# A change to a kernel

A Trainium2 kernel in raw Bass. Each change is traced through the code before it is run; then its result is given, and at the end why.

## The inputs

From the reference program:

~~~python
D_MODEL = 1024
BATCH = 1
SEQ = 512
DEPTH = 2
DEC_BATCH = 8
DEC_SEQ = 1
PAST_LEN = 4096
PAGE_SIZE = 128
N_EVEN = (DEPTH + 1) // 2
N_ODD = DEPTH // 2
D_PLE = 256
D_FF = 4 * D_MODEL
RMS_EPS = 1e-6
GN_EPS = 1e-5
CHUNK = 128
A_HEADS = 8
A_HD = 64
A_W = A_HEADS * A_HD
A_DECAY_LORA = 64
A_AAA_LORA = 64
A_GATE_LORA = 128
A_SHIFT_W = 3 * A_W + A_DECAY_LORA + A_AAA_LORA + A_GATE_LORA
A_SPLITS = [A_W, 2 * A_W, 3 * A_W, 3 * A_W + A_DECAY_LORA, 3 * A_W + A_DECAY_LORA + A_AAA_LORA]
A_LN_EPS = 64e-5
B_HEADS = 4
B_HD = 128
B_W = B_HEADS * B_HD
B_CONV = 4
B_IN_W = 4 * B_W + 2 * B_HEADS
B_SPLITS = [B_W, 2 * B_W, 3 * B_W, 4 * B_W, 4 * B_W + B_HEADS]
MIX0_IN = A_SHIFT_W + B_IN_W
MIX0_OUT = A_W + B_W
C_HEADS = 4
C_DK = 256
C_DV = 512
C_OUT_W = C_HEADS * C_DV
C_IN_W = 2 * C_HEADS * C_DK + 2 * C_OUT_W
ROPE_BASE = 10000.0
kernel_name = 'rwkv7_mlstm_retention_hybrid_step'
~~~

The reference program's inputs, by name, type and shape:

~~~text
x_prompt: float32 [1, 512, 1024]
x_sample: float32 [8, 1, 1024]
state_rwkv_shift: float32 [1, 8, 1792]
state_rwkv_S: float32 [1, 8, 8, 64, 64]
state_mlstm_conv: float32 [1, 8, 3, 1024]
state_mlstm_C: float32 [1, 8, 4, 128, 128]
state_mlstm_n: float32 [1, 8, 4, 128]
state_mlstm_m: float32 [1, 8, 4]
state_ret_S: float32 [1, 8, 4, 256, 512]
p_prompt: float32 [2, 1, 512, 256]
p_sample: float32 [2, 8, 1, 256]
norm_g: float32 [2, 4, 1024]
ffn_up: float32 [2, 1024, 4096]
ffn_down: float32 [2, 4096, 1024]
ple_gate: float32 [2, 1024, 1024]
ple_proj: float32 [2, 256, 1024]
mix0_w_in: float32 [1, 1024, 3848]
rw_mu: float32 [1, 1792]
rw_w0: float32 [1, 512]
rw_w2: float32 [1, 64, 512]
rw_a0: float32 [1, 512]
rw_a2: float32 [1, 64, 512]
rw_g2: float32 [1, 128, 512]
rw_kk: float32 [1, 512]
rw_ka: float32 [1, 512]
rw_rk: float32 [1, 8, 64]
rw_ln: float32 [1, 512]
ml_conv_w: float32 [1, 4, 1024]
ml_conv_b: float32 [1, 1024]
ml_i_bias: float32 [1, 4]
ml_f_bias: float32 [1, 4]
ml_gn: float32 [1, 512]
mix0_w_out: float32 [1, 1024, 1024]
ret_w_in: float32 [1, 1024, 6144]
ret_gn: float32 [1, 2048]
ret_w_out: float32 [1, 2048, 1024]
~~~

## The kernel

This version passes the check below. Parts that the changes do not touch are left out, as marked.

~~~python
from contextlib import ExitStack
from itertools import zip_longest
import numpy as np
import concourse.bass as bass
from concourse import mybir
F32 = mybir.dt.float32
F32R = mybir.dt.float32r
ALU = mybir.AluOpType
ACT = mybir.ActivationFunctionType
P = 128
D = 1024
KD = D // P
TP = 512
# ... lines 14 to 19 stand in the diff
KP = PLE // P
L = 128
# ... lines 22 to 26 left out
NA = 14
NB = 16
# ... lines 29 to 35 left out
    at, out = 0, {}
# ... lines 37 to 52 left out
        at, n = CON[name]
# ... lines 54 to 95 left out
    def __init__(self, sem, names, base=0):
        self.sem, self.names, self.base, self.at_now = sem, names, base, 0
    def at(self, name, it=0):
# ... lines 99 to 120 left out
HH = KF // 2
FFN0 = ["up0a", "down0a", "up0b", "down0b"]
FFN1 = ["up1a", "down1a", "up1b", "down1b"]
SPLIT = ["in0"] + FFN0 + ["gate0", "qkv", "g", "out1"] + FFN1 + ["gate1"]
GEMMS, RING, _s, _t, _r = {}, {}, 0, 0, 0
# ... lines 126 to 130 left out
    GEMMS[_name] = (_s, _t, _slabs, _tiles, _per)
# ... lines 132 to 134 left out
CHUNKS = {n: sum(4 * GEMMS[m][2] for m in SPLIT[:k]) for k, n in enumerate(SPLIT)}
FFN_CHUNKS = [CHUNKS["up0a"], CHUNKS["up1a"]]
# ... lines 137 to 145 left out
A_ORDER = [12, 13, 4, 5, 6, 7, 0, 1, 2, 3, 8, 9, 10, 11]
PIECES = 24
MX_ROUNDS = 48
def program(nc, stop=None, **dram):
    with ExitStack() as ctx:
        def sb(name, n):
            return ctx.enter_context(nc.sbuf_tensor(name, [P, n], F32))
        def sem(name):
            return ctx.enter_context(nc.semaphore(name))
# ... lines 155 to 160 stand in the diff
                return first.enter_context(nc.sbuf_tensor(name, [P, n], F32))
# ... lines 162 to 164 left out
            big = sb1("big", KF * T)
# ... lines 166 to 173 stand in the diff
        vrows, pick = vrows[:, :], pick[:, :]
        wh_t, wl_t = sbr("w_high", 2 * CHUNK), sbr("w_low", 2 * CHUNK)
        ps = ctx.enter_context(nc.psum_tensor("ps", [P, 8, 512], F32))
        def tiles(t, n=KD, w=T):
# ... lines 178 to 184 stand in the diff
        ub = big[:, NA * (T + 1):NA * (T + 1) + NB * T].rearrange("p (k t) -> p k t", t=T)
        rb = rb_t[:, :]
        tail = Space([free[:, :]])
        sqr = [tail.take(T), tail.take(T)]
        ss = tail.take(T)
        rt = tail.take(T)
        tmp = [tail.take(T), tail.take(T)]
        pt = tail.take(KP, T)
        def C(name, i=0, n=None):
            a, w = CON[name]
            n = w if n is None else n
            return con[:, a + i:a + i + n]
        def V(name, i=0, n=1):
            a, _ = VEC[name]
# ... lines 199 to 211 stand in the diff
        s_rb = sem("rinv_ready")
        s_sq = sem("square_ready")
# ... lines 214 to 220 left out
        s_xl = sem("x_low_ready")
        s_gh, s_gl = sem("gate_x_high_ready"), sem("gate_x_low_ready")
# ... lines 223 to 235 left out
        def part(name, names_by_engine):
            return {k: Steps(sem(f"{name}_{k}"), v, int(k == "dve")) for k, v in names_by_engine.items()}
        def gemm(pe, name, nk, rhs, before=None):
            slab0, tile0, slabs, ntiles, per = GEMMS[name]
            def slab(i, s, count, waits):
                pe.wait_ge(s_w[s], 16 * (RING[name] // 2 + 1) + 16 * i)
                for mt in range(count):
                    pe.wait_ge(s_bank, (tile0 + s * per + mt + 1) + 2 * per * i)
                    par = (s * per + mt) % 2
                    for kt in range(nk):
                        if waits and s == 0 and mt == 0:
# ... lines 247 to 259 stand in the diff
            for kt in range(KD):
                pe.wait_ge(s_xg, 8 * n + kt + 1)
                for hf in range(2):
                    mm = pe.matmul(ps[:, 4 + hf, 0:HALF], C("mean_d"),
                                   hid[:, 24 + kt, hf * HALF:(hf + 1) * HALF], start=(kt == 0), stop=(kt == KD - 1))
                if kt == KD - 1:
                    mm.then_inc(s_st, 1)
                if beside and kt:
                    beside(kt - 1)
            if beside:
                beside(KD - 1)
# ... lines 271 to 277 left out
        def act_rms(act, r):
# ... lines 279 to 281 left out
            nc.scalar.activation(two(rt), ps[:, 4:6, 0:HALF], ACT.Sqrt, bias=RMS_EPS).then_inc(s_rt, 1)
        def dve_rinv(dve, r):
            dve.wait_ge(s_rt, r + 1)
            nc.vector.reciprocal(rb, rt).then_inc(s_rb, 1)
            dve.wait_ge(s_rb, r + 1)
        def act_prenorm(act, n, h, gain, ready, xg, ahead=None):
            for kt in range(KD):
# ... lines 289 to 291 left out
                nc.scalar.activation(xg[:, kt, :], h[:, kt, :], ACT.Copy, scale=V("norm_g", gain * 8 + kt))
                nc.scalar.activation(hid[:, 24 + kt, :], h[:, kt, :], ACT.Square).then_inc(s_xg, 1)
        def act_outproj(act, name, n, out, ahead=None):
            for mt in range(KD):
# ... lines 296 to 305 stand in the diff
                if mt == 0:
                    nc.gpsimd.tensor_copy(ss, sqr[0]).then_inc(s_ss, 1)
                else:
                    pool.wait_ge(s_ss, 7 * n + mt)
                    nc.gpsimd.tensor_tensor(ss, ss, sqr[mt % 2], ALU.add).then_inc(s_ss, 1)
        def dve_residual(dve, n, out, h, gain, split=None):
            def low(kt):
                lyr, g = split
                if g is None:
                    dve.wait_ge(s_gh, 8 * lyr + kt + 1)
                    nc.vector.tensor_tensor(hl[:, kt, :], h[:, kt, :], hh[:, 8 + kt, :].bitcast(F32),
                                            ALU.subtract).then_inc(s_gl, 1)
                    return
                dve.wait_ge(s_xg, 8 * (2 * lyr + 1) + kt + 1)
                nc.vector.scalar_tensor_tensor(xl[:, kt, :], h[:, kt, :], V("norm_g", g * 8 + kt),
                                               xh[:, kt, :].bitcast(F32), ALU.mult, ALU.subtract).then_inc(s_xl, 1)
            for kt in range(KD):
# ... lines 323 to 327 left out
                nc.vector.tensor_tensor(h[:, kt, :], h[:, kt, :], tmp[0], ALU.add).then_inc(s_h, 1)
# ... lines 329 to 332 left out
        ds = bass.ds
# ... lines 334 to 386 left out
        ready_d = [Steps(sem(f"chunk_factors_half{h}"), ["at", "bt", "kt", "rt"]) for h in range(2)]
# ... lines 388 to 428 left out
                    v.tensor_tensor(b.kt, uah(4, h, g), b.qq, ALU.mult).then_inc(*yd.step("kt"))
# ... lines 430 to 922 left out
        def pe_rwkv1(pe):
            def after(steps, name, it=0):
                pe.wait_ge(*steps.at(name, it))
            flat = lambda x: x.rearrange("p j t -> p (j t)")
# ... lines 927 to 1248 left out
        def pe_mlstm1(pe):
            def after(steps, name, it=0):
                pe.wait_ge(*steps.at(name, it))
            flat = lambda x: x.rearrange("p j t -> p (j t)")
# ... lines 1253 to 1304 left out
            pe.matmul(ps[:, 4, 0:32], C("mean128"), flat(ys), start=True, stop=True).then_inc(*np2.step("var"))
# ... lines 1306 to 1321 left out
        def dve_in0(dve):
            v = nc.vector
            v.memset(ua[:, :, 0:1], 0.0).then_inc(s_zc, 1)
            dve.wait_ge(s_zc, 1)
            dve.wait_ge(s_vec, 16)
            with dve.Fori(0, 2) as i:
                for m in range(4):
# ... lines 1329 to 1335 stand in the diff
                    o = acc[s]
                    v.tensor_scalar(o, u(0, T), w(3), vec[:, ds(VEC["cb"][0] + t, 1)], ALU.mult,
# ... lines 1338 to 1346 left out
            with dve.Fori(0, 2) as i:
# ... lines 1348 to 1354 stand in the diff
            hbuf[1][0:4, 3 * T:3 * T + TP]
        def dve_rows(dve):
# ... lines 1357 to 1362 left out
            v.tensor_tensor(two(ir), ps[0:4, 6:8, 0:HALF], two(rb[0:4]), ALU.mult).then_inc(*row_d.step("i"))
            after(row_d, "i")
            v.tensor_scalar(ir, ir, V("ib")[0:4], None, ALU.add).then_inc(*row_d.step("ib"))
            v.tensor_tensor(two(fr), ps[32:36, 6:8, 0:HALF], two(rb[32:36]), ALU.mult).then_inc(*row_d.step("f"))
# ... lines 1367 to 1432 left out
        def dve_tiles(dve):
# ... lines 1434 to 1437 left out
            def shift(m):
                a_ = A_ORDER[m]
                u, d = ua[:, a_, 1:], sqr[0]
                dve.wait_ge(s_bank, NB + m + 3)
                dve.wait_ge(s_shf, m + 1)
                v.tensor_tensor(d[:, 0:TP], ua[:, a_, 0:TP], ua[:, a_, 1:TP + 1], ALU.subtract)
                v.tensor_tensor(d[:, TP:], V("shift", NS * a_, NS), ua[:, a_, TP + 1:], ALU.subtract).then_inc(s_sub, 1)
                dve.wait_ge(s_sub, m + 1)
                dve.wait_ge(s_raw, 8 + m + 1)
# ... lines 1447 to 1453 stand in the diff
                if tasks:
                    do, m = tasks.pop(0)
                    do(m)
            in_tile_rounds(one_step(dve_rows(dve), dve_mlstm(dve), dve_mlstm1(dve)), first, last)
# ... lines 1458 to 1500 left out
        def act_tiles(act):
# ... lines 1502 to 1507 left out
            for k in range(12):
# ... lines 1509 to 1511 left out
                if k < 4:
                    a.activation(two(sig[:, j, :]), src, ACT.Sigmoid, bias=V("w0", j)).then_inc(s_lc, 1)
                elif k < 8:
                    a.activation(two(aa[:, j, :]), src, ACT.Sigmoid, bias=V("a0", j)).then_inc(s_lc, 1)
# ... lines 1516 to 1520 left out
                else:
                    a.activation(two(gg[:, j, :]), src, ACT.Copy).then_inc(s_lc, 1)
            act.wait_ge(s_out, MIXER_STORES)
            act.wait_ge(s_cso, 16)
        def pe_tiles(pe):
            pe.wait_ge(s_con, 16)
            pe.wait_ge(s_vec, 16)
            for kt in range(KD):
                for hf in range(2):
                    for x in (xh, xl):
                        mm = pe.matmul(ps[0:36, 6 + hf, 0:HALF], V("wif", 36 * kt, 36),
                                       x[:, kt, hf * HALF:(hf + 1) * HALF].bitcast(F32),
# ... lines 1533 to 1549 stand in the diff
            def last(r):
                for _ in range(plan[r] - (plan[r - 1] if r else 0)):
                    next(tiles_)
            in_tile_rounds(one_step(pe_rows(pe), pe_mlstm(pe), pe_mlstm1(pe)), lambda m: None, last)
# ... lines 1554 to 1556 left out
            pe.wait_ge(s_bank, NA + NB + 2)
            for k in range(12):
# ... lines 1559 to 1564 left out
                for hf in range(2):
                    cols = slice(1 + hf * HALF, 1 + hf * HALF + HALF)
# ... lines 1567 to 1615 left out
        t_q, c_q = GEMMS["qkv"][1], CHUNKS["qkv"]
        LEAD = 20
        STEPS = CH * NG
        B_K, B_V, B_O, B_S, B_Y = 2, 3, 4, 5, 7
        def hh_at(m):
            h, e = m // 4, m % 4
            return 8 * (e // 2) + 2 * h + e % 2
# ... lines 1623 to 1629 left out
        def dve_qkv(dve):
            v = nc.vector
            t0, base = GEMMS["qkv"][1], CHUNKS["qkv"]
            with dve.Fori(0, 4) as i:
                for pair in range(2):
# ... lines 1635 to 1646 stand in the diff
                    v.tensor_tensor(p1, x1, C("cos"), ALU.mult).then_inc(s_rope, 1)
                    v.tensor_tensor(p2, x2, C("sin"), ALU.mult).then_inc(s_rope, 1)
# ... lines 1649 to 1651 left out
                    v.tensor_tensor(p1, x1, C("sin"), ALU.mult).then_inc(s_rope, 1)
                    v.tensor_tensor(p2, x2, C("cos"), ALU.mult).then_inc(s_rope, 1)
                    dve.wait_ge(s_rope, 16 * i + (n + 6))
                    v.tensor_tensor(y(1), p1, p2, ALU.add).then_inc(s_rope, 1)
                    dve.wait_ge(s_rope, 16 * i + (n + 7))
# ... lines 1657 to 1670 stand in the diff
            dve.wait_ge(s_silu, m + 1)
            if m < 8:
                nc.vector.tensor_copy(gs[:, m, :], tmp[m % 2][:, TP:])
            nc.vector.scalar_tensor_tensor(y, y, V("rgn", m), tmp[m % 2][:, 0:n], ALU.mult, ALU.mult).then_inc(s_yg, 1)
# ... lines 1675 to 1679 left out
        def dve_ret(dve):
# ... lines 1681 to 1690 left out
            for s in range(STEPS):
                h, g, at = place(s)
                def after(steps, name, back=0):
                    dve.wait_ge(*steps.at(name, s - back))
# ... lines 1695 to 1702 stand in the diff
                if g == 0:
                    dve.wait_ge(s_bank, t_q + 16 + 4 * h + 3 + 3)
                    vs = hid[:, 16 + 4 * h:20 + 4 * h, TP:]
# ... lines 1706 to 1787 left out
        def act_gate_silu(act, m):
            act.wait_ge(s_bank, t_q + 32 + m + 3)
            nc.scalar.activation(tmp[m % 2], tmp[m % 2], ACT.Silu).then_inc(s_silu, 1)
        def act_gate_high(act, m):
            n = TP if m < 8 else T
            act.wait_ge(s_yg, m + 1)
            nc.scalar.activation(hh[:, hh_at(m), 0:n], hid[:, 16 + m, 0:n], ACT.Copy).then_inc(s_yh, 1)
        def act_ret(act):
            a = nc.scalar
            act.wait_ge(s_rope, 65)
            a.activation(ks, hid[:, 8:16, TP:], ACT.Copy, scale=CDK ** -0.5).then_inc(s_ks, 1)
            a.activation(pick, C("pick"), ACT.Copy).then_inc(s_sel, 1)
            def decay(s):
                act.wait_ge(s_rin[s % 2], 16 * (s // 2 + 1))
                r = ring[:, 4 * (s % 2):4 * (s % 2) + 4, :]
                a.activation(r, r, ACT.Copy, scale=CDEC_ONE[s // NG]).then_inc(s_dec, 1)
            for s in range(STEPS):
                h, g, at = place(s)
# ... lines 1806 to 1811 stand in the diff
                if g == 0:
                    act.wait_ge(s_vrp, h + 1)
                    a.activation(vrows[0:24], ps[0:24, B_S, :], ACT.Copy).then_inc(s_vrc, 1)
# ... lines 1815 to 1822 left out
                             bias=nmu[s % 2]).then_inc(*ea.step("yn"))
# ... lines 1824 to 1829 stand in the diff
            a.activation(sdS, mvS[:, 1:2], ACT.Sqrt, bias=GN_EPS).then_inc(*ea1.step("sd"))
            act_gate_high(act, 3)
# ... lines 1832 to 1837 stand in the diff
                if m == 8:
                    act.wait_ge(*ed1.at("g"))
                    for half in range(2):
                        a.activation(hh_first(half), by_half(ysg)[:, half], ACT.Copy).then_inc(*ea1.step(f"hi{half}"))
        def pe_ret(pe):
            def tile_parts(m, par, need):
# ... lines 1844 to 1855 stand in the diff
            def sum_samples(s):
# ... lines 1857 to 1865 left out
            for s in range(STEPS):
# ... lines 1867 to 1870 left out
                pe.wait_ge(s_bank, t_q + LEAD + 2)
# ... lines 1872 to 1879 left out
                pe.wait_ge(s_bank, t_q + 16 + 4 * h + 3 + 3)
# ... lines 1881 to 1940 left out
        def act_high(act, base, c, i=0, free=None):
            act.wait_ge(s_chunk[c % 4], 16 * (base // 4 + c // 4 + 1) + 16 * i)
            if free:
                act.wait_ge(*free)
            nc.scalar.activation(wh[c % 2], raw[c % 4], ACT.Copy).then_inc(s_wh, 1)
# ... lines 1946 to 1984 stand in the diff
            with pe.Fori(int(begun), n // 4) as i:
                for m in range(4):
                    tile(m, i, waits if m == 0 else None)
            for m in range(n - n % 4, n):
                tile(m)
# ... lines 1990 to 1995 stand in the diff
                                           xh[:, kt, :].bitcast(F32), ALU.mult, ALU.subtract).then_inc(s_xl, 1)
        def pe_ffn(pe, lyr):
            for part in range(2):
                up, down = f"up{lyr}{'ab'[part]}", f"down{lyr}{'ab'[part]}"
# ... lines 2000 to 2006 stand in the diff
                        up_tile(m)
                with pe.Fori(1 - part, HH // 4) as i:
                    for m in range(4):
                        up_tile(m, i)
                t0 = GEMMS[down][1]
                with pe.Fori(0, KD // 2) as i:
                    for m in range(2):
                        pe.wait_ge(s_bank, (t0 + m + 1) + 2 * i)
                        for k in range(2):
# ... lines 2016 to 2023 stand in the diff
            for part in range(2):
                up, down = f"up{lyr}{'ab'[part]}", f"down{lyr}{'ab'[part]}"
# ... lines 2026 to 2031 stand in the diff
                        a.activation(sqr[m % 2], tmp[m % 2], ACT.Square).then_inc(s_hid, 1)
                        act.wait_ge(s_hid, (32 * lyr + 16 * part + m + 3) + 4 * i)
                        a.activation(hh[:, ds(4 * i + m, 1), :].squeeze(1), sqr[m % 2], ACT.Copy).then_inc(s_hh, 1)
                t0 = GEMMS[down][1]
# ... lines 2036 to 2046 stand in the diff
                        act.wait_ge(s_ss, (n + m - 1) + 2 * i)
                        a.activation(sqr[m], out[:, ds(2 * i + m, 1), :].squeeze(1), ACT.Square).then_inc(s_sq, 1)
# ... lines 2049 to 2051 left out
        def dve_ffn(dve, lyr, out):
            v = nc.vector
            for part in range(2):
                up, down = f"up{lyr}{'ab'[part]}", f"down{lyr}{'ab'[part]}"
# ... lines 2056 to 2065 stand in the diff
                        at = ds(4 * i + m, 1)
                        v.tensor_tensor(hl[:, at, :].squeeze(1), sqr[m % 2], hh[:, at, :].squeeze(1).bitcast(F32),
                                        ALU.subtract).then_inc(s_hl, 1)
                t0 = GEMMS[down][1]
# ... lines 2070 to 2079 stand in the diff
                        down_tile(m, i)
        def pe_proj(pe, lyr):
            pe.wait_ge(s_pj_w, 16 * (lyr + 1))
# ... lines 2083 to 2089 stand in the diff
                for kt in range(KP):
                    for hf in range(2):
                        at = (mt * KP + kt) * P
                        mm = pe.matmul(ps[:, 4 + 2 * (mt % 2) + hf, 0:HALF], pjw[:, at:at + P],
# ... lines 2094 to 2099 left out
        def act_ple(act, lyr, hn, more):
            a = nc.scalar
            for mt in range(-2, KD):
                if mt >= 0:
                    act.wait_ge(s_h, 8 * (2 * lyr + 1) + mt + 1)
                    a.activation(hh[:, 8 + mt, :], hb[lyr][:, mt, :], ACT.Copy).then_inc(s_gh, 1)
                if mt + 2 < KD:
                    act.wait_ge(s_pj, 8 * lyr + mt + 3)
                    p4 = 4 + 2 * (mt % 2)
# ... lines 2109 to 2120 stand in the diff
                    a.activation(xh[:, kt, :], hn[:, kt, :], ACT.Copy, scale=V("norm_g", 32 + kt))
                    a.activation(hid[:, 24 + kt, :], hn[:, kt, :], ACT.Square).then_inc(s_xg, 1)
        def dve_ple(dve, lyr, h, hn):
            v = nc.vector
# ... lines 2125 to 2130 stand in the diff
                dve.wait_ge(s_pjc, 8 * lyr + mt + 1)
                v.tensor_tensor(e, e, hid[:, mt, :], ALU.mult).then_inc(s_pl, 1)
                dve.wait_ge(s_pl, 8 * lyr + mt + 1)
                v.tensor_tensor(hn[:, mt, :], h[:, mt, :], e, ALU.add).then_inc(s_hn, 1)
        def pe_out1(pe):
            t0 = GEMMS["out1"][1]
            with pe.Fori(0, KD // 2) as i:
                for m in range(2):
# ... lines 2139 to 2157 stand in the diff
            sp.dma_start(vec[:, 0:ng], dram["vec"][:, 0:ng]).then_inc(s_first, 16)
            sp.dma_start(con[:, 0:P], dram["con"][:, 0:P]).then_inc(s_first, 16)
            for k in range(4):
                part_k = slice(2 * T * k, 2 * T * (k + 1))
                sp.dma_start(hbuf[0][:, part_k], dram["x"][:, part_k]).then_inc(s_x[k], 16)
            def chunks(name, slabs, before=None, first=0):
                slab0, base = GEMMS[name][0], CHUNKS[name]
                if first == 0:
                    if before:
                        sp.wait_ge(s_tile, before)
                    for c in range(4):
                        sp.dma_start(raw[c], dram["w"][slab0][:, c * CHUNK:(c + 1) * CHUNK]).then_inc(s_chunk[c], 16)
                if slabs > 1:
                    with sp.Fori(max(first, 1), slabs) as i:
                        for c in range(4):
                            sp.wait_ge(s_wl, (base + c - 3) + 4 * i)
                            sp.dma_start(raw[c], dram["w"][slab0 + i][:, c * CHUNK:(c + 1) * CHUNK]).then_inc(s_chunk[c], 16)
            def proj_weights(lyr):
                _, t0, _, n, _ = GEMMS[f"up{lyr}b"]
                sp.wait_ge(s_tile, t0 + n)
# ... lines 2178 to 2262 left out
                sp.wait_ge(s_ro[s], 128)
# ... lines 2264 to 2271 stand in the diff
            pe.wait_ge(*sd2.at("out"))
            pe.wait_ge(*rn_d.at("o3"))
            gemm(pe, "out0", KD, lambda kt, hf: ua[:, kt, cols(hf, 1)] if kt < 4 else ub[:, kt - 4, cols(hf)])
            pe_postnorm(pe, 0)
            pe_prenorm(pe, 1, first_tile(pe, GEMMS["up0a"][1], FFN_CHUNKS[0],
                                         lambda kt: [(s_xl, 8 + kt + 1)]))
# ... lines 2278 to 2284 stand in the diff
            pe_out1(pe)
            pe_postnorm(pe, 2)
            pe_prenorm(pe, 3, first_tile(pe, GEMMS["up1a"][1], FFN_CHUNKS[1],
                                         lambda kt: [(s_xl, 24 + kt + 1)]))
# ... lines 2289 to 2295 stand in the diff
            act_prenorm(act, 0, hb[0], 0, lambda kt: (s_x[kt // 2], 16), xh, lambda: act_high(act, 0, 0))
# ... lines 2297 to 2305 left out
                act_high(act, FFN_CHUNKS[0], c, 0, (s_tile, GEMMS["up0a"][1]))
# ... lines 2307 to 2328 left out
        def _(dve):
# ... lines 2330 to 2335 stand in the diff
                dve.wait_ge(s_xg, kt + 1)
# ... lines 2337 to 2360 left out
            dve_rinv(dve, 4)
# ... lines 2362 to 2368 stand in the diff
            dve_residual(dve, 2, hb[0], hb[1], 5, (1, 6))
# ... lines 2370 to 2385 left out
def lay_out(i):
# ... lines 2387 to 2398 left out
        at, n = VEC[name]
# ... lines 2400 to 2420 left out
    hf = HH * P
# ... lines 2422 to 2466 left out
~~~

## The check

Each version is built for the chip and then run in the instruction-level simulator with its race detector on. The run must end, and the outputs must be finite and agree with the reference within bounds. A version can fail by a data race, a semaphore race, a deadlock, NaN or inf, wrong values, a read of memory that it has not written, or a refusal by the build. The simulator fills memory that was never written with NaN and refuses most reads of bytes that still belong to an earlier tile.

## Change 1, to the kernel above

~~~diff
--- before.py
+++ after.py
@@ -14,6 +14,7 @@
 NS = 8
 T = TP + NS
 HALF = T // 2
+HEAD = 240
 FF = 4 * D
 KF = FF // P
 PLE = 256
@@ -155,6 +156,7 @@
         con, vec = sb("con", NCON), sb("vec", NVEC)
         hbuf = [sb("h_a", KD * T), sb("h_b", KD * T)]
         rb_t = sb("rb", T)
+        head_copy = sb("head_copy", HEAD)[:, :]
         free = sb("free", 8 * T)
         with ExitStack() as first:
             def sb1(name, n):
@@ -166,8 +168,7 @@
             slot = [sb1("slot0", SLAB), sb1("slot1", SLAB)]
         def sbr(name, n):
             return ctx.enter_context(nc.sbuf_tensor(name, [P, n], F32R))
-        xh_t, xl_t = sbr("x_high", KD * T), sbr("x_low", KD * T)
-        hh_t, hl_t = sbr("hidden_high", HH * T), sbr("hidden_low", HH * T)
+        xs_t, hs_t = sbr("x_split", 2 * KD * T), sbr("hidden_split", 2 * HH * T)
         under_slot0 = sbr("under_slot0", SLAB)
         vrows, v3, pick = sbr("v_rows", CDV), sbr("v_split", 4 * 24), sbr("row_choice", NS)
         v3 = v3[:, :].rearrange("p (e n) -> p e n", e=4)
@@ -178,7 +179,8 @@
             return t[:, 0:n * w].rearrange("p (k t) -> p k t", t=w)
         hb = [tiles(t) for t in hbuf]
         xg, hid = tiles(xg_t), tiles(big, KF)
-        xh, xl, hh, hl = tiles(xh_t), tiles(xl_t), tiles(hh_t, HH), tiles(hl_t, HH)
+        x_hl, h_hl = tiles(xs_t, 2 * KD), tiles(hs_t, 2 * HH)
+        xh, xl, hh, hl = x_hl[:, 0:KD, :], x_hl[:, KD:, :], h_hl[:, 0:HH, :], h_hl[:, HH:, :]
         raw = [slot[0][:, c * CHUNK:(c + 1) * CHUNK] for c in range(4)]
         wh, wl = [[t[:, c * CHUNK:(c + 1) * CHUNK] for c in range(2)] for t in (wh_t, wl_t)]
         ua = big[:, 0:NA * (T + 1)].rearrange("p (k t) -> p k t", t=T + 1)
@@ -199,13 +201,23 @@
             return vec[:, a + i:a + i + n]
         def two(ap):
             return ap.rearrange("p (a n) -> p a n", a=2)
+        flat = ps[:, :, :].rearrange("p b n -> p (b n)")
         def bank(par):
-            return ps[:, 2 * par:2 * par + 2, 0:HALF]
+            at = 1024 * par + 512 - HEAD
+            return flat[:, at:at + T]
+        def bank_parts(par):
+            at = 1024 * par + 512 - HEAD
+            return flat[:, at:at + HEAD], flat[:, at + HEAD:at + T]
+        def bank_pair(par):
+            at = 1024 * par + 512 - 2 * HEAD
+            return flat[:, at:at + 2 * HEAD]
+        token_parts = [slice(0, HEAD), slice(HEAD, T)]
         s_vec, s_con = sem("vec_loaded"), sem("con_loaded")
         s_first, s_x = sem("first_constants_loaded"), [sem(f"x_loaded{k}") for k in range(4)]
         s_w = [sem("slab_loaded0"), sem("slab_loaded1")]
         s_tile = sem("tile_done")
         s_bank = sem("bank_free")
+        s_pair, s_hc, s_sum = sem("head_pair_done"), sem("head_copied"), sem("head_summed")
         s_xg = sem("xg_ready")
         s_st = sem("stats_done")
         s_rt = sem("rms_ready")
@@ -247,13 +259,24 @@
                             pe.wait_ge(*waits(kt))
                         for hf in range(2):
                             at = (mt * nk + kt) * P
-                            mm = pe.matmul(ps[:, 2 * par + hf, 0:HALF], slot[s][:, at:at + P], rhs(kt, hf),
+                            mm = pe.matmul(bank_parts(par)[hf], slot[s][:, at:at + P], rhs(kt, hf),
                                            start=(kt == 0), stop=(kt == nk - 1))
                     mm.then_inc(s_tile, 1)
             whole = ntiles // (2 * per)
             with pe.Fori(0, whole) as i:
                 for s in range(2):
                     slab(i, s, per, before)
+        def summed(t):
+            return t - 8 * (t >= GEMMS["up0a"][1]) - GEMMS["out0"][1] + 2
+        def act_head(act, t, par, ahead=0):
+            act.wait_ge(s_pair, summed(t) - 1 + ahead)
+            act.wait_ge(s_sum, summed(t) - 1 + ahead)
+            nc.scalar.activation(head_copy, bank_pair(par)[:, 0:HEAD], ACT.Copy).then_inc(s_hc, 1)
+        def dve_sum(dve, t, par, ahead=0):
+            dve.wait_ge(s_hc, summed(t) - 1 + ahead)
+            head = bank_parts(par)[0]
+            nc.vector.tensor_tensor(head, head, head_copy, ALU.add).then_inc(s_sum, 1)
+            dve.wait_ge(s_tile, (t + 1) + ahead)
         def tile_at(name, k, i=0, step=0):
             return (GEMMS[name][1] + k + 1) + step * i
         def pe_prenorm(pe, n, beside=None):
@@ -296,10 +319,12 @@
                 if ahead:
                     ahead(act, mt)
                 act.wait_ge(s_tile, tile_at(name, mt))
+                if ahead:
+                    act.wait_ge(s_sum, summed(tile_at(name, mt) - 1))
                 if 7 * n + mt >= 2:
                     act.wait_ge(s_ss, 7 * n + mt - 1)
-                nc.scalar.activation(two(sqr[mt % 2]), bank(mt % 2), ACT.Square).then_inc(s_sq, 1)
-                nc.scalar.activation(two(out[:, mt, :]), bank(mt % 2), ACT.Copy).then_inc(s_bank, 1)
+                nc.scalar.activation(sqr[mt % 2], bank(mt % 2), ACT.Square).then_inc(s_sq, 1)
+                nc.scalar.activation(out[:, mt, :], bank(mt % 2), ACT.Copy).then_inc(s_bank, 1)
         def pool_sum(pool, n):
             for mt in range(KD - 1):
                 pool.wait_ge(s_sq, 8 * n + mt + 1)
@@ -1329,7 +1354,7 @@
                     t, s = 4 * i + m, m % 2
                     u = lambda a, b: ub[:, ds(t, 1), a:b].squeeze(1)
                     dve.wait_ge(s_tile, t + 1)
-                    v.tensor_tensor(two(u(0, T)), bank(s), two(rb), ALU.mult).then_inc(s_bank, 1)
+                    v.tensor_tensor(u(0, T), bank(s), rb, ALU.mult).then_inc(s_bank, 1)
                     dve.wait_ge(s_bank, t + 3)
                     dve.wait_ge(s_cvd, t + 1)
                     w = lambda j: vec[:, ds(VEC["cw"][0] + 8 * j + t, 1)]
@@ -1348,7 +1373,7 @@
                 for m in range(4):
                     t = 4 * i + m
                     dve.wait_ge(s_tile, t + 8 + 1)
-                    v.tensor_tensor(two(ub[:, ds(t + 8, 1), :].squeeze(1)), bank(m % 2), two(rb),
+                    v.tensor_tensor(ub[:, ds(t + 8, 1), :].squeeze(1), bank(m % 2), rb,
                                     ALU.mult).then_inc(s_bank, 1)
                     dve_low(dve, 0, 8 + m + 2, i)
         ir, fr, er, zr = hbuf[1][0:4, 0:T], hbuf[1][0:4, T:2 * T], hbuf[1][0:4, 2 * T:3 * T], \
@@ -1447,7 +1472,7 @@
                 v.scalar_tensor_tensor(u, d, V("mu", a_), u, ALU.mult, ALU.add).then_inc(s_shf, 1)
             def first(m):
                 dve.wait_ge(s_tile, NB + m + 1)
-                v.tensor_tensor(two(ua[:, A_ORDER[m], 1:]), bank(0), two(rb), ALU.mult).then_inc(s_bank, 1)
+                v.tensor_tensor(ua[:, A_ORDER[m], 1:], bank(0), rb, ALU.mult).then_inc(s_bank, 1)
                 tasks.insert(0, (low, m))
                 tasks.append((shift, m))
             def last(r):
@@ -1533,17 +1558,13 @@
                                        start=(kt == 0 and x is xh), stop=(kt == KD - 1 and x is xl))
             mm.then_inc(*row_p.step("if"))
             def all_tiles():
-                hi, lo_ = part_of(xh), part_of(xl)
                 for m in range(NA):
                     pe.wait_ge(s_bank, NB + m + (2 if m else 1))
                     pe.wait_ge(s_wl, NB + m + 1)
                     for kt in range(KD):
-                        at = slice(kt * P, (kt + 1) * P)
-                        for n, (w, y) in enumerate([(wh, hi), (wh, lo_), (wl, hi)]):
-                            for hf in range(2):
-                                mm = pe.matmul(ps[:, hf, 0:HALF], w[m % 2][:, at], y(kt, hf),
-                                               start=(kt == 0 and n == 0), stop=(kt == KD - 1 and n == 2))
-                            if kt == KD - 1 and n == 2:
+                        for piece in range(3):
+                            mm = pe_plain_piece(pe, piece, m, 0, x_split, kt, kt == 0, kt == KD - 1)
+                            if kt == KD - 1 and piece == 2:
                                 mm.then_inc(s_tile, 1)
                             yield
             tiles_ = all_tiles()
@@ -1635,12 +1656,14 @@
                     x1, x2, p1, p2 = rp_x
                     t = t0 + 2 * pair
                     n = 8 * pair
-                    dve.wait_ge(s_tile, (t + 1) + 4 * i)
+                    dve_sum(dve, t, 0, 4 * i)
+                    dve.wait_ge(s_sum, summed(t) + 4 * i)
                     dve.wait_ge(s_rope, 16 * i + (n + 1))
-                    v.tensor_tensor(two(x1), bank(0), two(rb), ALU.mult).then_inc(s_bank, 1)
+                    v.tensor_tensor(x1, bank(0), rb, ALU.mult).then_inc(s_bank, 1)
                     dve_low(dve, base, 2 * pair + 2, i)
-                    dve.wait_ge(s_tile, (t + 2) + 4 * i)
-                    v.tensor_tensor(two(x2), bank(1), two(rb), ALU.mult).then_inc(s_bank, 1)
+                    dve_sum(dve, t + 1, 1, 4 * i)
+                    dve.wait_ge(s_sum, summed(t + 1) + 4 * i)
+                    v.tensor_tensor(x2, bank(1), rb, ALU.mult).then_inc(s_bank, 1)
                     dve.wait_ge(s_bank, (t + 4) + 4 * i)
                     dve_low(dve, base, 2 * pair + 3, i)
                     y = lambda k: hid[:, ds(4 * i + (2 * pair + k), 1), :].squeeze(1)
@@ -1657,14 +1680,17 @@
                     v.memset(ss[:, 0:1], 0.0).then_inc(s_rope, 2)
             def values(i):
                 for m in range(4):
-                    dve.wait_ge(s_tile, (t0 + 16 + m + 1) + 4 * i)
-                    v.tensor_tensor(two(hid[:, ds(4 * i + (16 + m), 1), :].squeeze(1)), bank(m % 2), two(rb),
+                    dve_sum(dve, t0 + 16 + m, m % 2, 4 * i)
+                    dve.wait_ge(s_sum, summed(t0 + 16 + m) + 4 * i)
+                    v.tensor_tensor(hid[:, ds(4 * i + (16 + m), 1), :].squeeze(1), bank(m % 2), rb,
                                     ALU.mult).then_inc(s_bank, 1)
                     dve_low(dve, base, 16 + m + 2, i)
             values(0)
         def dve_gate_in(dve, m):
-            dve.wait_ge(s_tile, t_q + 32 + m + 1)
-            nc.vector.tensor_tensor(two(tmp[m % 2]), bank(0 if m < 4 else m % 2), two(rb), ALU.mult).then_inc(s_bank, 1)
+            par = 0 if m < 4 else m % 2
+            dve_sum(dve, t_q + 32 + m, par)
+            dve.wait_ge(s_sum, summed(t_q + 32 + m))
+            nc.vector.tensor_tensor(tmp[m % 2], bank(par), rb, ALU.mult).then_inc(s_bank, 1)
         def dve_gate_mult(dve, m):
             n = TP if m < 8 else T
             y = hid[:, 16 + m, 0:n]
@@ -1695,8 +1721,9 @@
                 if s:
                     m = LEAD + s - 1
                     if m < 32:
-                        dve.wait_ge(s_tile, t_q + m + 1)
-                        v.tensor_tensor(two(hid[:, m, :]), bank(0), two(rb), ALU.mult).then_inc(s_bank, 1)
+                        dve_sum(dve, t_q + m, 0)
+                        dve.wait_ge(s_sum, summed(t_q + m))
+                        v.tensor_tensor(hid[:, m, :], bank(0), rb, ALU.mult).then_inc(s_bank, 1)
                     else:
                         dve_gate_in(dve, m - 32)
                     dve_low(dve, c_q, m + 2)
@@ -1806,6 +1833,7 @@
                 def after(steps, name):
                     act.wait_ge(*steps.at(name, s))
                 if s:
+                    act_head(act, t_q + LEAD + s - 1, 0)
                     act_high(act, c_q, LEAD + s + 1, 0, (s_tile, t_q + LEAD + s))
                 after(ep, "vr")
                 a.activation(vTk[s % 2], ps[:, B_V, :], ACT.Copy).then_inc(*ea.step("vt"))
@@ -1824,6 +1852,7 @@
                 decay(s)
                 after(ep, "yt")
                 a.activation(hid[:, 16 + 4 * h:20 + 4 * h, at], bk(B_V), ACT.Copy).then_inc(*ea.step("yo"))
+            act_head(act, t_q + 35, 0)
             act_high(act, c_q, 37, 0, (s_tile, t_q + 36))
             act_gate_silu(act, 3)
             act.wait_ge(*ed1.at("ag"))
@@ -1832,6 +1861,7 @@
             act.wait_ge(*ed1.at("nm"))
             a.activation(yS, ps[:, B_Y, :], ACT.Identity, scale=sdS, bias=nmS).then_inc(*ea1.step("yn"))
             for m in range(4, 16):
+                act_head(act, t_q + 32 + m, m % 2)
                 act_high(act, c_q, 32 + m + 2, 0, (s_tile, t_q + 32 + m + 1))
                 act_gate_silu(act, m)
                 act_gate_high(act, m)
@@ -1844,12 +1874,7 @@
                 pe.wait_ge(s_bank, need)
                 pe.wait_ge(s_wl, c_q + m + 1)
                 for kt in range(8):
-                    at = slice(kt * P, (kt + 1) * P)
-                    for w, y, lo in [(wh, part_of(xh), 0), (wh, part_of(xl), 1), (wl, part_of(xh), 1)]:
-                        for hf in range(2):
-                            mm = pe.matmul(ps[:, 2 * par + hf, 0:HALF], w[m % 2][:, at], y(kt, hf),
-                                           start=(kt == 0 and w is wh and lo == 0),
-                                           stop=(kt == 7 and w is wl))
+                    mm = pe_step(pe, m, par, x_split, kt, kt == 0, kt == 7)
                     if kt == 7:
                         mm.then_inc(s_tile, 1)
                     yield
@@ -1946,39 +1971,59 @@
         def dve_low(dve, base, c, i=0):
             dve.wait_ge(s_wh, (base + c + 1) + 4 * i)
             nc.vector.tensor_tensor(wl[c % 2], raw[c % 4], wh[c % 2].bitcast(F32), ALU.subtract).then_inc(s_wl, 1)
-        part_of = lambda t, k0=0: (lambda kt, hf: t[:, k0 + kt, hf * HALF:(hf + 1) * HALF])
-        def pe_step(pe, c, par, x, lo, kt, start, stop):
+        x_split = lambda kt: (x_hl, kt, KD + kt)
+        gate_split = lambda kt: (h_hl, 8 + kt, HH + kt)
+        hidden_split = lambda k: (lambda kt: (h_hl, 8 * k + kt, HH + 8 * k + kt))
+        def pe_piece(pe, piece, c, par, x, kt, first, last):
+            t, hi, lo = x(kt)
             at = slice(kt * P, (kt + 1) * P)
-            for w, y in [(wh, x), (wh, lo), (wl, x)]:
-                for hf in range(2):
-                    mm = pe.matmul(ps[:, 2 * par + hf, 0:HALF], w[c % 2][:, at], y(kt, hf),
-                                   start=(start and kt == 0 and w is wh and y is x),
-                                   stop=(stop and kt == 7 and w is wl))
+            head, rest = bank_parts(par)
+            if piece == 0:
+                return pe.matmul(bank_pair(par).rearrange("p (a n) -> p a n", a=2), wh[c % 2][:, at],
+                                 t[:, hi:lo + 1:lo - hi, token_parts[0]], start=first, stop=False)
+            if piece == 1:
+                mm = pe.matmul(head, wl[c % 2][:, at], t[:, hi, token_parts[0]], start=False, stop=last)
+                if last:
+                    mm.then_inc(s_pair, 1)
+                return pe.matmul(rest, wh[c % 2][:, at], t[:, hi, token_parts[1]], start=first, stop=False)
+            pe.matmul(rest, wh[c % 2][:, at], t[:, lo, token_parts[1]], start=False, stop=False)
+            return pe.matmul(rest, wl[c % 2][:, at], t[:, hi, token_parts[1]], start=False, stop=last)
+        def pe_plain_piece(pe, piece, c, par, x, kt, first, last):
+            t, hi, lo = x(kt)
+            w = [wh, wh, wl][piece][c % 2][:, kt * P:(kt + 1) * P]
+            for out, at in zip(bank_parts(par), token_parts):
+                mm = pe.matmul(out, w, t[:, [hi, lo, hi][piece], at], start=first and piece == 0,
+                               stop=last and piece == 2)
             return mm
-        def pe_chunk(pe, base, c, i, par, x, lo, start, stop, waits=None):
+        def pe_step(pe, c, par, x, kt, first, last, piece_of=None):
+            for piece in range(3):
+                mm = (piece_of or pe_piece)(pe, piece, c, par, x, kt, first, last)
+            return mm
+        def pe_chunk(pe, base, c, i, par, x, start, stop, waits=None, piece_of=None):
             pe.wait_ge(s_wl, (base + c + 1) + 4 * i)
             for kt in range(8):
                 if waits:
                     for w in waits(kt):
                         pe.wait_ge(*w)
-                mm = pe_step(pe, c, par, x, lo, kt, start, stop)
+                mm = pe_step(pe, c, par, x, kt, start and kt == 0, stop and kt == 7, piece_of)
             return mm
-        def first_tile(pe, t0, base, waits, x=part_of(xh), lo=part_of(xl)):
+        def first_tile(pe, t0, base, waits, x=x_split, piece_of=None):
             def beside(kt):
                 if kt == 0:
                     pe.wait_ge(s_bank, t0 + 1)
                     pe.wait_ge(s_wl, base + 1)
                 for w in waits(kt):
                     pe.wait_ge(*w)
-                mm = pe_step(pe, 0, 0, x, lo, kt, True, True)
+                mm = pe_step(pe, 0, 0, x, kt, kt == 0, kt == KD - 1, piece_of)
                 if kt == KD - 1:
                     mm.then_inc(s_tile, 1)
             return beside
-        def pe_split(pe, name, waits, hi=part_of(xh), lo=part_of(xl), only=None, begun=False):
+        def pe_split(pe, name, waits, x=x_split, only=None, begun=False, piece_of=None):
             t0, n = GEMMS[name][1], only or GEMMS[name][3]
             def tile(m, i=0, waits=None):
                 pe.wait_ge(s_bank, (t0 + m + 1) + 4 * i)
-                pe_chunk(pe, CHUNKS[name], m, i, m % 2, hi, lo, True, True, waits).then_inc(s_tile, 1)
+                pe_chunk(pe, CHUNKS[name], m, i, m % 2, x, True, True, waits,
+                         piece_of).then_inc(s_tile, 1)
             if begun:
                 for m in range(1, 4):
                     tile(m)
@@ -1990,6 +2035,7 @@
         def act_qkv(act):
             with act.Fori(0, LEAD // 4) as i:
                 for m in range(4):
+                    act_head(act, t_q + m, m % 2, 4 * i)
                     act_high(act, c_q, m + 2, i, (s_tile, (t_q + m + 1) + 4 * i))
         def dve_x_low(dve, x, gain, kt):
             nc.vector.scalar_tensor_tensor(xl[:, kt, :], x[:, kt, :], V("norm_g", gain * 8 + kt),
@@ -2000,7 +2046,7 @@
                 t0 = GEMMS[up][1]
                 def up_tile(m, i=0):
                     pe.wait_ge(s_bank, (t0 + m + 1) + 4 * i)
-                    pe_chunk(pe, FFN_CHUNKS[lyr], 32 * part + m, i, m % 2, part_of(xh), part_of(xl), True,
+                    pe_chunk(pe, FFN_CHUNKS[lyr], 32 * part + m, i, m % 2, x_split, True,
                              True).then_inc(s_tile, 1)
                 if part == 0:
                     for m in range(1, 4):
@@ -2016,8 +2062,8 @@
                             waits = None
                             if m == 0:
                                 waits = lambda kt, k=k: [(s_hl, 32 * lyr + 16 * part + 8 * k + kt + 3)]
-                            mm = pe_chunk(pe, FFN_CHUNKS[lyr], 32 * part + 16 + 2 * m + k, i, m, part_of(hh, 8 * k),
-                                          part_of(hl, 8 * k), k == 0, k == 1, waits)
+                            mm = pe_chunk(pe, FFN_CHUNKS[lyr], 32 * part + 16 + 2 * m + k, i, m, hidden_split(k),
+                                          k == 0, k == 1, waits)
                             mm.then_inc([s_half, s_tile][k], 1)
         def act_ffn(act, lyr, out):
             a = nc.scalar
@@ -2026,6 +2072,7 @@
                 t0 = GEMMS[up][1]
                 with act.Fori(0, HH // 4) as i:
                     for m in range(4):
+                        act_head(act, t0 + m, m % 2, 4 * i)
                         act_high(act, FFN_CHUNKS[lyr], 32 * part + m + 2, i, (s_tile, (t0 + m + 1) + 4 * i))
                         act.wait_ge(s_bank, (t0 + m + 3) + 4 * i)
                         act.wait_ge(s_hl, (32 * lyr + 16 * part + m + 1) + 4 * i)
@@ -2036,11 +2083,12 @@
                 def down_tile(m, i):
                     c = 32 * part + 16 + 2 * m + 2
                     act_high(act, FFN_CHUNKS[lyr], c, i, (s_half, (24 * lyr + 8 * part + m + 1) + 2 * i))
+                    act_head(act, t0 + m, m, 2 * i)
                     act_high(act, FFN_CHUNKS[lyr], c + 1, i, (s_tile, (t0 + m + 1) + 2 * i))
                     if part == 0:
-                        act.wait_ge(s_tile, (t0 + m + 1) + 2 * i)
+                        act.wait_ge(s_sum, summed(t0 + m) + 2 * i)
                         act.wait_ge(s_bank, (t0 + m + 2) + 2 * i)
-                        a.activation(two(out[:, ds(2 * i + m, 1), :].squeeze(1)), bank(m), ACT.Copy).then_inc(s_bank, 1)
+                        a.activation(out[:, ds(2 * i + m, 1), :].squeeze(1), bank(m), ACT.Copy).then_inc(s_bank, 1)
                     else:
                         n = 7 * (2 * lyr + 1)
                         act.wait_ge(s_bank, (t0 + m + 3) + 2 * i)
@@ -2056,10 +2104,11 @@
                 t0 = GEMMS[up][1]
                 with dve.Fori(0, HH // 4) as i:
                     for m in range(4):
-                        dve.wait_ge(s_tile, (t0 + m + 1) + 4 * i)
+                        dve_sum(dve, t0 + m, m % 2, 4 * i)
+                        dve.wait_ge(s_sum, summed(t0 + m) + 4 * i)
                         dve.wait_ge(s_bank, (t0 + m + 2) + 4 * i)
                         dve.wait_ge(s_hid, (32 * lyr + 16 * part + m + 1) + 4 * i)
-                        v.scalar_tensor_tensor(two(tmp[m % 2]), bank(m % 2), 0.0, two(rb), ALU.max,
+                        v.scalar_tensor_tensor(tmp[m % 2], bank(m % 2), 0.0, rb, ALU.max,
                                                ALU.mult).then_inc(s_bank, 1)
                         dve_low(dve, FFN_CHUNKS[lyr], 32 * part + m + 2, i)
                         dve.wait_ge(s_hh, (32 * lyr + 16 * part + m + 1) + 4 * i)
@@ -2070,10 +2119,11 @@
                 def down_tile(m, i):
                     c = 32 * part + 16 + 2 * m + 2
                     dve_low(dve, FFN_CHUNKS[lyr], c, i)
+                    dve_sum(dve, t0 + m, m, 2 * i)
                     dve_low(dve, FFN_CHUNKS[lyr], c + 1, i)
                     if part:
-                        dve.wait_ge(s_tile, (t0 + m + 1) + 2 * i)
-                        o = two(out[:, ds(2 * i + m, 1), :].squeeze(1))
+                        dve.wait_ge(s_sum, summed(t0 + m) + 2 * i)
+                        o = out[:, ds(2 * i + m, 1), :].squeeze(1)
                         v.tensor_tensor(o, bank(m), o, ALU.add).then_inc(s_bank, 1)
                 with dve.Fori(0, KD // 2) as i:
                     for m in range(2):
@@ -2083,7 +2133,7 @@
             pe.wait_ge(s_pt, 16 * (lyr + 1))
             pe.wait_ge(s_rt, 4 * lyr + 4)
             gate_tile = first_tile(pe, GEMMS[f"gate{lyr}"][1], CHUNKS[f"gate{lyr}"],
-                                   lambda kt: [(s_gl, 8 * lyr + kt + 1)], part_of(hh, 8), part_of(hl))
+                                   lambda kt: [(s_gl, 8 * lyr + kt + 1)], gate_split)
             for mt in range(KD):
                 if mt >= 2:
                     pe.wait_ge(s_pjc, 8 * lyr + mt - 1)
@@ -2109,12 +2159,14 @@
                     a.activation(two(hid[:, mt + 2, :]), ps[:, p4:p4 + 2, 0:HALF], ACT.Copy).then_inc(s_pjc, 1)
             for mt in range(KD + 1):
                 if mt < KD:
+                    act_head(act, GEMMS[f"gate{lyr}"][1] + mt, mt % 2)
                     act.wait_ge(s_tile, tile_at(f"gate{lyr}", mt))
                     if mt < KD - 2 or more:
                         act_high(act, CHUNKS[f"gate{lyr}"], mt + 2)
+                    act.wait_ge(s_sum, summed(GEMMS[f"gate{lyr}"][1] + mt))
                     if mt >= 2:
                         act.wait_ge(s_hn, 8 * lyr + mt - 1)
-                    a.activation(two(sqr[mt % 2]), bank(mt % 2), ACT.Sigmoid).then_inc(s_bank, 1)
+                    a.activation(sqr[mt % 2], bank(mt % 2), ACT.Sigmoid).then_inc(s_bank, 1)
                 if mt and more:
                     kt = mt - 1
                     act.wait_ge(s_hn, 8 * lyr + mt)
@@ -2125,6 +2177,7 @@
             _, t0, _, _, _ = GEMMS[f"gate{lyr}"]
             for mt in range(KD):
                 e = sqr[mt % 2]
+                dve_sum(dve, t0 + mt, mt % 2)
                 if mt < KD - 2 or lyr == 0:
                     dve_low(dve, CHUNKS[f"gate{lyr}"], mt + 2)
                 dve.wait_ge(s_bank, t0 + mt + 3)
@@ -2139,19 +2192,20 @@
                     pe.wait_ge(s_bank, (t0 + m + 1) + 2 * i)
                     for k in range(2):
                         mm = pe_chunk(pe, CHUNKS["out1"], 2 * m + k, i, m,
-                                      lambda kt, hf, k=k: hh[:, hh_at(8 * k + kt), hf * HALF:(hf + 1) * HALF],
-                                      part_of(hl, 8 * k), k == 0, k == 1,
+                                      lambda kt, k=k: (h_hl, hh_at(8 * k + kt), HH + 8 * k + kt), k == 0, k == 1,
                                       (lambda kt, k=k: [(s_yl, 8 * k + kt + 1), ed1.at("low1")]) if m == 0 else None)
                         mm.then_inc([s_half, s_tile][k], 1)
         def out1_ahead(act, mt):
             if mt < KD - 1:
                 act_high(act, CHUNKS["out1"], 2 * mt + 2, 0, (s_half, 16 + mt + 1))
+            act_head(act, GEMMS["out1"][1] + mt, mt % 2)
+            if mt < KD - 1:
                 act_high(act, CHUNKS["out1"], 2 * mt + 3, 0, (s_tile, GEMMS["out1"][1] + mt + 1))
         s_silu, s_yg = sem("gate_silu"), sem("gated")
         s_yh, s_yl = sem("gated_high_ready"), sem("gated_low_ready")
         s_x2, s_st1 = sem("x_reloaded"), sem("rwkv_sample_state_stored")
         block = ctx.enter_context(nc.Block())
-        cols = lambda hf, off=0: slice(off + hf * HALF, off + (hf + 1) * HALF)
+        cols = lambda hf, off=0: slice(off + token_parts[hf].start, off + token_parts[hf].stop)
         @block.sync
         def _(sp):
             ng = VEC["norm_g"][1]
@@ -2264,8 +2318,9 @@
         @block.tensor
         def _(pe):
             pe.wait_ge(s_first, 32)
-            pe_prenorm(pe, 0, first_tile(pe, GEMMS["in0"][1], CHUNKS["in0"], lambda kt: [(s_xl, kt + 1)]))
-            pe_split(pe, "in0", None, only=NB, begun=True)
+            pe_prenorm(pe, 0, first_tile(pe, GEMMS["in0"][1], CHUNKS["in0"], lambda kt: [(s_xl, kt + 1)],
+                                         piece_of=pe_plain_piece))
+            pe_split(pe, "in0", None, only=NB, begun=True, piece_of=pe_plain_piece)
             pe_tiles(pe)
             pe_rwkv(pe)
             in_turn(pe_rnorm(pe), pe_rwkv1(pe))
@@ -2278,7 +2333,7 @@
             pe_ffn(pe, 0)
             pe_postnorm(pe, 1)
             pe_proj(pe, 0)
-            pe_split(pe, "gate0", None, part_of(hh, 8), part_of(hl), begun=True)
+            pe_split(pe, "gate0", None, gate_split, begun=True)
             pe_prenorm(pe, 2)
             pe_split(pe, "qkv", lambda kt: [(s_xl, 16 + kt + 1)], only=LEAD)
             pe_ret(pe)
@@ -2289,7 +2344,7 @@
             pe_ffn(pe, 1)
             pe_postnorm(pe, 3)
             pe_proj(pe, 1)
-            pe_split(pe, "gate1", None, part_of(hh, 8), part_of(hl), begun=True)
+            pe_split(pe, "gate1", None, gate_split, begun=True)
         @block.scalar
         def _(act):
             act.wait_ge(s_first, 32)
@@ -2330,6 +2385,7 @@
             nc.vector.memset(tmp[0][:, 0:1], 0.0).then_inc(s_bank, 2)
             nc.vector.memset(tmp[1][:, 0:1], 0.0).then_inc(s_hid, 2)
             nc.vector.memset(tmp[1][:, 1:2], 0.0).then_inc(s_hl, 2)
+            nc.vector.memset(tmp[1][:, 2:3], 0.0).then_inc(s_sum, 1)
             for n, s in enumerate([md.sem, ed.sem, s_shf, s_cvd, s_cvd, s_rope]):
                 nc.vector.memset(tmp[0][:, n + 1:n + 2], 0.0).then_inc(s, 1)
             for kt in range(KD):
@@ -2362,7 +2418,10 @@
             dve_qkv(dve)
             dve_ret(dve)
             for c in range(2, 16):
+                if c % 2:
+                    dve_sum(dve, GEMMS["out1"][1] + c // 2 - 1, (c // 2 - 1) % 2)
                 dve_low(dve, CHUNKS["out1"], c)
+            dve_sum(dve, GEMMS["out1"][1] + 7, 1)
             for c in range(2):
                 dve_low(dve, FFN_CHUNKS[1], c)
             dve_rinv(dve, 5)
~~~

### Trace

1. Hunks in order.
   - `HEAD = 240`; `head_copy` (960 B per partition); `xs_t`/`hs_t` replace four F32R tensors.
   - `x_hl`, `h_hl` become the views behind `xh, xl, hh, hl`.
   - `flat`, `bank`, `bank_parts`, `bank_pair`, `token_parts`; semaphores `s_pair`, `s_hc`, `s_sum`.
   - `gemm` writes `bank_parts`; `summed`, `act_head`, `dve_sum` are new; `act_outproj` gets an `s_sum` wait.
   - `dve_in0` and `first` drop `two(...)`; `all_tiles` uses `pe_plain_piece`.
   - `dve_qkv`, `values`, `dve_gate_in`, `dve_ret` sum first; `act_ret` and its tail copy heads; `tile_parts` uses `pe_step`.
   - `pe_piece`, `pe_step`, `pe_chunk`, `first_tile`, `pe_split` are rewritten.
   - `act_qkv`, the ffn functions, `act_ple`, `dve_ple`, `out1_ahead`, `cols` and the call sites follow; a memset adds 1 to `s_sum`; the out1 DVE loop gains sums.

2. PSUM geometry. T = 520. For par 0, `bank` starts at 512-240 = 272 and ends at 792. The head is 272..511 in bank 0, and the rest is 512..791, which is bank 1 columns 0..279. `bank_pair(0)` is 32..511, all in bank 0. For par 1 the same ranges gain 1024: banks 2 and 3. Each matmul output stays in one bank, and the pair has 480 columns, under 512. VectorE and ScalarE read 520 contiguous words across two banks; the advanced-details page of the Trainium skill says one instruction may read several PSUM banks. Legal.

3. Does the arithmetic come out? Piece 0 puts wh·hi in 32..271 and wh·lo in 272..511. Piece 1 adds wl·hi to 272..511. The copied 240 columns are 32..271, and `dve_sum` adds them to the head, giving wh·hi + wh·lo + wl·hi. The rest gets wh·hi, wh·lo and wl·hi directly. These are the same three terms as the removed loop.

4. Do the start flags hurt? At kt = 0, the pair has `start=first` in bank 0 and piece 1's rest has `start=first` in bank 1. All others are False. By the PSUM page, a start clears only its own bank × quadrants, and the two starts hit different banks, so no partial sum is lost. For down and out1 tiles, k = 1 passes `start` False and keeps accumulating. The pair has `stop=False` always, so no matmul of the tile that writes columns 32..271 carries a stop itself; the stop is on piece 1's matmul into the head of the same bank. The same page says last_mm behaves as 0x0, so the data is complete. Whether the builder objects to a missing stop is not shown.

5. Moving operand `t[:, hi:lo+1:lo-hi, token_parts[0]]`. Up tile kt = 0: 0:9:8 gives 0 and 8. Last kt: 7:16:8 gives 7 and 15, within 16. Gate: 8+kt and 16+kt, and `hl` index kt is 16+kt. Hidden k = 1, kt = 7: 15 and 31. Out1 with `hh_at` 0..15 and lo 16..31 always gives exactly two entries. The largest possible step is 31·520 = 16120 elements, below 32768. Each waits list precedes its kt, so the earlier read of lo is covered by `s_xl`, `s_hl`, `s_gl` or `s_yl`.

6. Do the merged tensors move an aliased address? Sizes before: 4160+4160+8320+8320 words; after: 8320+16640, the same 24960, with `hh` still at 8320. Anything overlapping through the `first` stack keeps its relative place. `head_copy` sits before `free`, outside that stack. Its growth is 960 B, and the total cannot be formed from the printed lines.

7. Name `flat`: `pe_rwkv1` and `pe_mlstm1` bind their own local `flat` lambdas, so they do not alter the one `bank` reads.

8. Semaphore numbers. `in0` has 30 tiles (NA+NB), `out0` 8. With `up0a` at 38 after `out0` at 30, `summed(38)` = 38-8-30+2 = 2. ScalarE waits `s_pair` >= 1 and `s_sum` >= 1 (the memset), VectorE waits `s_hc` >= 1, and its sum makes `s_sum` 2. Next tile: pair 2, sum 2, copy 2, then sum 3. In a middle `Fori` trip i = 2, m = 3 of `up0a`, t = 49: `summed(41)`-1+8 = 12, the twelfth tile. `in0` and `out0` use plain pieces or `gemm`, so neither raises `s_pair`. Down tiles raise it once, only where `stop and kt == 7`. Each of the three has one incrementing engine.

9. Is `head_copy` or the bank overwritten early? ScalarE rewrites `head_copy` after `s_sum` of the previous tile. VectorE touches the head after `s_hc`. While PE finishes the rest it writes bank 2par+1, and the copy and sum use bank 2par: no collision. Full-tile readers wait for both `s_tile` and `s_sum`. Down part 0 on ScalarE lost its explicit `s_tile` wait, but `act_high(... c + 1, i, (s_tile, ...))` just before carries it. PE's reuse waits for `s_bank`, raised after the sum, hence after the copy.

10. Can the three engines block? Up: ScalarE copies head t, raises `s_wh`, then waits for VectorE's bank release; VectorE sums on `s_hc`, releases, lowers. Down: ScalarE does high(c), head, high(c+1); VectorE does low(c), sum, low(c+1). Order matches. Gate: head, high, then the `s_sum` wait, against sum, low. Closes.

11. Out1: VectorE at c = 3 sums tile 0 on par 0, at c = 5 tile 1 on par 1, at c = 15 tile 6, then tile 7 on par 1. ScalarE's `out1_ahead` does high(2mt+2), head(mt), high(2mt+3), and at mt = 7 only the head. Eight of each, and `summed(tile_at(name, mt) - 1)` names tile mt.

12. Qkv and retention: `act_qkv` heads tiles 0..19 with m % 2; VectorE does 16 in pairs (par 0, 1) and 4 in `values`. In step s both take tile 20+s-1 on par 0. Tile 35 uses par 0 on both; `dve_gate_in` takes m % 2 from m = 4, as does the tail loop. Could the tail lock, with tile 36's head placed after `ed1.at("nm")`? VectorE's low for chunk 38 already needed ScalarE past that point. Where `dve_gate_in(dve, 4)` stands against "nm" is left out. Likewise PE's wait before each retention tile now needs ScalarE to have reached that step; the printed PE lines do not show a wait that reverses this.

13. In0 plain path: `all_tiles` yields three times per kt as before, with start at piece 0, stop at piece 2 and `s_tile` on the last matmul. `gemm` with `cols(hf, 1)` reads 1..240 and 241..520, widths 240 and 280, equal to the outputs. `x_split` is defined before it is used as a default argument.

14. Weighing: no fault follows from the printed lines. The riskiest new access is ScalarE's read of `bank_pair` while PE is still on the tile; it is closed by `mm.then_inc(s_pair, 1)` on the last matmul into that bank, with the remainder in the next bank. Residual risks are the unseen tail order, the pair's absent stop and 960 B of space. The forecast is a pass.

Verdict before the run: it passes the check (chance of passing: 82 in 100).

### Result

The version passed the check. It also gave the right result on a Trainium2 chip.

## Why change 1 passed

A near version failed with a data race:

~~~text
PsumBankConflict: PSUM bank conflict (core 0): Activation READ(ps) and the earlier PE WRITE(ps) both use PSUM bank 0, partitions 0-31, and nothing orders them: the earlier instruction is PE instruction #3895 and engine Activation is only synchronized with PE instructions through #3892.
Prior Instruction I-4475 :  PE Matmult out=[dt.float32@ps_set+272:[[4096, 128], [1, 240]]] in=[dt.float32r@x_split_set+3640:[[8320, 128], [1, 240]], dt.float32r@w_low_set+896:[[2048, 128], [1, 128]]] start_tensor_calc=False stop_tensor_calc=True tile_size=(128, 128) tile_position=(0, 0) 
[cut]
~~~

From that version to this one (the hunks that bear on the fault; 2 others are left out):

~~~diff
--- before.py
+++ after.py
@@ -1978,13 +1980,12 @@
             head, rest = bank_parts(par)
             if piece == 0:
-                mm = pe.matmul(bank_pair(par).rearrange("p (a n) -> p a n", a=2), wh[c % 2][:, at],
-                               t[:, hi:lo + 1:lo - hi, token_parts[0]], start=first, stop=False)
+                return pe.matmul(bank_pair(par).rearrange("p (a n) -> p a n", a=2), wh[c % 2][:, at],
+                                 t[:, hi:lo + 1:lo - hi, token_parts[0]], start=first, stop=False)
+            if piece == 1:
+                mm = pe.matmul(head, wl[c % 2][:, at], t[:, hi, token_parts[0]], start=False, stop=last)
                 if last:
                     mm.then_inc(s_pair, 1)
-                return mm
-            if piece == 1:
-                pe.matmul(rest, wh[c % 2][:, at], t[:, hi, token_parts[1]], start=first, stop=False)
-                return pe.matmul(rest, wh[c % 2][:, at], t[:, lo, token_parts[1]], start=False, stop=False)
-            pe.matmul(head, wl[c % 2][:, at], t[:, hi, token_parts[0]], start=False, stop=last)
+                return pe.matmul(rest, wh[c % 2][:, at], t[:, hi, token_parts[1]], start=first, stop=False)
+            pe.matmul(rest, wh[c % 2][:, at], t[:, lo, token_parts[1]], start=False, stop=False)
             return pe.matmul(rest, wl[c % 2][:, at], t[:, hi, token_parts[1]], start=False, stop=last)
         def pe_plain_piece(pe, piece, c, par, x, kt, first, last):
~~~

`act_head` reads `bank_pair(par)[:, 0:HEAD]` after `s_pair`, before `s_tile`, so PE is still working on the tile. That is safe only if no later matmul of the tile writes the same bank. At kt = 7, `mm.then_inc(s_pair, 1)` sits on the wl·hi matmul into `head`. The three matmuls after it write only `rest`, from column 512 of the par 0 span, which is the next bank. The Trainium skill's TensorE page says MATMULs complete in program order, so this increment covers every earlier write to the pair.

In the near version the increment sat on piece 0. Two `rest` matmuls followed, then `head`. That is the message's spacing: Activation is synchronized through #3892, and #3895 writes `ps_set+272` with 240 columns. ScalarE's read covers columns 32 to 271, so the two share no bytes but share bank 0. The deciding rule is in the message and on the skill's PSUM page: two engines must be ordered per bank, not per address. `dve_sum` now runs before its `s_tile` wait and relies on the same increment through `s_hc`. Whole-tile readers of paired tiles then hold both `s_tile` and `s_sum`.

The trace in hindsight. Step 9 decided it, with step 2's bank split and step 8's counts; the real cause was reached. One false phrase, in step 9: "Full-tile readers wait for both `s_tile` and `s_sum`". The readers of `in0` tiles in `dve_in0` and `first` wait for `s_tile` alone, as does `act_outproj` without `ahead`. This is harmless, since those tiles have no pair to sum. Steps 6 and 12 left the space total and part of the retention order on unprinted lines, and step 8 took the tile order from unprinted lines. The pass settles that the kernel fits, that the check accepts columns 32 to 271 without a stop on their own matmul, and that the tested run does not deadlock.

To carry over. When a reader is released before a PE tile is finished, list the matmuls issued after the one carrying the increment and check that none writes the reader's PSUM bank, even at other columns.
